# A change to a kernel

A Trainium2 kernel in raw Bass. Each change is traced through the code before it is run; then its result is given, and at the end why.

## The inputs

From the reference program:

~~~python
D_MODEL = 1024
BATCH = 1
SEQ = 512
DEPTH = 2
GRID_W = 64
CTX_LEN = 256
EPS = 1e-6
N_MOD = 6
ATTN_HEADS = 8
ATTN_KV_HEADS = 2
HEAD_DIM = 64
AXIS_DIM = HEAD_DIM // 2
ROPE_THETA = 10000.0
Q_BLOCK = 128
SSM_HEADS = 8
SSM_HEAD_DIM = 64
SSM_D_INNER = SSM_HEADS * SSM_HEAD_DIM
SSM_GROUPS = 2
SSM_STATE = 64
SSM_CONV_W = 3
SSM_CHUNK = 128
SSM_CONV_DIM = SSM_D_INNER + 2 * SSM_GROUPS * SSM_STATE
Q_DIM = ATTN_HEADS * HEAD_DIM
KV_DIM = ATTN_KV_HEADS * HEAD_DIM
IDX_K = Q_DIM
IDX_V = IDX_K + KV_DIM
IDX_Z = IDX_V + KV_DIM
IDX_XBC = IDX_Z + SSM_D_INNER
IDX_DT = IDX_XBC + SSM_CONV_DIM
IN_PROJ_DIM = IDX_DT + 2 * SSM_HEADS
MIX_OUT_DIM = Q_DIM + SSM_D_INNER
SC_CONV_W = 3
FFN_HIDDEN = -(-(8 * D_MODEL) // (3 * 256)) * 256
N_EVEN = (DEPTH + 1) // 2
N_ODD = DEPTH // 2
DEPTH_2 = 1
RWKV_HEADS = 16
RWKV_DIM = RWKV_HEADS * HEAD_DIM
DECAY_LORA = 64
AAA_LORA = 64
GATE_LORA = 160
GN_EPS = HEAD_DIM * 1e-5
DIL_GROUPS = ((128, 1), (512, 4), (2048, 16))
def setup_inputs(seed=0):
    out = dict(first_inputs(seed))
    for name, value in second_inputs(seed + 1).items():
        if name != "x":
            out[name + "_2"] = value
    return out
def setup_inputs(seed=0):
    import zlib
    import numpy as np
    out = dict(_drawn_inputs(seed))
    spreads = {}
    factors = {'ctx': 3.714,
     'hy_q_norm': 8.0,
     'hy_k_norm': 8.0,
     'hy_conv_b': 6.76,
     'hy_d_skip': 7.593,
     'hy_ssm_norm': 3.781,
     'norm_mix_g_2': 4.506,
     'w2_2': 3.586,
     'a0_2': 4.531,
     'k_k_2': 28.87,
     'k_a_2': 3.186,
     'gn_w_2': 39.382,
     'gn_b_2': 42.418,
     'norm_x_g_2': 8.0,
     'norm_mem_g_2': 8.0,
     'norm_ffn_g_2': 15.73,
     'norm_final_g_2': 7.531}
    for name, (base, spread) in spreads.items():
        noise = np.random.default_rng([zlib.crc32(name.encode()), seed]).standard_normal(out[name].shape)
        drawn = base * np.exp(spread * noise) if base else spread * noise
        out[name] = jnp.asarray(drawn.astype(out[name].dtype))
    for name, factor in factors.items():
        out[name] = (out[name] * factor).astype(out[name].dtype)
    return out
~~~

## The kernel

This version passes the check below. Parts that the changes do not touch are left out, as marked.

~~~python
from contextlib import ExitStack
import concourse.bass as bass
import numpy as np
from concourse import mybir
F32 = mybir.dt.float32
F32R = mybir.dt.float32r
ALU = mybir.AluOpType
ACT = mybir.ActivationFunctionType
AXX = mybir.AxisListType.X
AXXY = mybir.AxisListType.XY
ds = bass.ds
P = 128
D = 1024
# ... lines 14 to 17 left out
NT, NC, NA = T // P, TC // P, TA // P
BANK = 512
EPS = 1e-6
HEAD = 64
NPAIR = 4
GRID_W = 64
# ... lines 24 to 32 left out
CHUNK = 64
# ... lines 34 to 71 left out
def const_tables():
# ... lines 73 to 87 left out
    rows = np.repeat(np.arange(T // GRID_W), GRID_W).astype(f)
    cols = np.tile(np.arange(GRID_W), T // GRID_W).astype(f)
# ... lines 90 to 94 left out
    strict, incl = (sc < tc).astype(f), (sc <= tc).astype(f)
# ... lines 96 to 116 left out
    def __init__(self, sem, steps, loop=False):
        self.sem, self.steps, self.n = sem, steps.split(), len(steps.split())
        self.credit, self.at = self.n if loop else 0, 0
    def done(self, step, i=0):
        return i * self.n + (self.credit + self.steps.index(step) + 1)
# ... lines 122 to 124 left out
    def step(self, name):
        assert self.steps[self.at % self.n] == name, (name, self.steps[self.at % self.n])
        self.at += 1
        return 1
# ... lines 129 to 214 left out
def two_blocks(nc, a, consts_d, bias_d, out):
    ctx = ExitStack()
    with ctx:
        def sb(name, n, parts=P):
            return ctx.enter_context(nc.sbuf_tensor(name, [parts, n], F32))
        def sem(name):
            return ctx.enter_context(nc.semaphore(name))
        def prog(name, steps, loop=False):
            return Progress(sem(name), steps, loop)
        def cut(tensor, at, *shape):
# ... lines 225 to 229 left out
            return view.rearrange(f"p ({' '.join(names)}) -> p {' '.join(names)}", **{k: v for k, v in zip(names, shape)})
        def part(name, byte, at, *shape):
# ... lines 232 to 237 left out
        PS = ctx.enter_context(nc.psum_tensor("PS", [P, 8, BANK], F32))
        bank = [PS[:, b, :] for b in range(8)]
        def banks(b, n):
            return PS[:, b:b + n, :].rearrange("p b n -> p (b n)")
        CONST = sb("CONST", sum(CONSTS.values()))
        const, _at = {}, 0
        for _name, _n in CONSTS.items():
# ... lines 245 to 351 left out
        ring.plan("rw", RW_PAIRS - 1, [1, 1, 1, 4])
# ... lines 353 to 364 left out
        in_pe = prog("in_pe", "lead " + " ".join(f"t{m}" for m in range(12)) + " cols")
        in_act = prog("in_act", "lead silu_c silu_cc " + " ".join(f"e{m}" for m in range(12)) + " cols")
        in_dve = prog("in_dve", "eps")
        ada_zero = prog("ada_zero", "first")
        ada_ctx, ada_pe = prog("ada_ctx", "s0 s1 s2 s3", loop=True), prog("ada_pe", "first")
        blocks_pe, blocks_dve = (prog(f"blocks_{e}", " ".join(f"b{b}" for b in range(len(ADA_BLOCKS)))) for e in ("pe", "dve"))
        ada_dve = prog("ada_dve", "mod gain modc gainc")
        norm_lat, norm_ctx = NormStage(prog, "norm_lat", True), NormStage(prog, "norm_ctx", True)
        hy_act = prog("hy_act", "q0 sq0 q1 sq1 root0 k ksq root1 q2 sq2 kroot q3 sq3 root2 z0 root3")
# ... lines 374 to 377 left out
        by_step = lambda names: " ".join(names(g) for g in range(STEPS))
# ... lines 379 to 384 left out
        cv_dve = prog("cv_dve", " ".join(f"a{j} b{j} c{j}" for j in range(XBC_TILES)))
        cv_act = prog("cv_act", " ".join(f"s{j}" for j in range(XBC_TILES)))
        dt_dve = prog("dt_dve", "skip neg abs u d r ru corr pos sp dt dta acs tot wdt")
        dt_act = prog("dt_act", "aexp e l dte dcy")
        ss_pe = prog("ss_pe", " ".join(f"tx{c}" for c in range(NA)) + " tb0 tb1 cb0 cb1 acs tot")
# ... lines 390 to 395 left out
        xw_dve = prog("xw_dve", " ".join(f"x{d}{i}" for i in range(NPAIR) for d in range(2)))
        sl_dve = prog("sl_dve", "xdt0 xdt1 m0 ce0 df2 m1 ce1 df3 "
                      "f_c0 b_c1 f_0 b_3 f_1 b_2 f_2 b_1 f_3 b_0 m2 ce2 ce3 m3 h0 h1 y gy", loop=True)
        ada2_dve = prog("ada2_dve", "g1 g2 g3")
# ... lines 400 to 404 left out
        shifted_parts = "z0 " + " ".join(f"z{k + 1} l{k}" for k in range(KD - 1)) + f" l{KD - 1}"
        all_high = "".join(f" hi{k}" for k in range(KD))
# ... lines 407 to 413 left out
        sl2_dve = prog("sl2_dve", " ".join(f"w{f} v{f} a{f} b{f} c{f} y{f} x{f} l{f}" for f in range(4)), loop=True)
        one_act, one_pe = prog("one_act", " ".join(f"sq{k}" for k in range(KD)) + " root"), prog("one_pe", "ssq")
        one_dve, one_pool = prog("one_dve", "f sq eps rstd"), prog("one_pool", " ".join([f"a{k}" for k in range(1, KD - 1)] + [f"x{k}" for k in range(KD)]))
        both_act = prog("both_act", "scale")
        LEVELS = (2, 4, 8, 16, 32)
        levels = range(len(LEVELS))
        norm_mix2 = ScaleStage(prog, "norm_mix2", "rstd " + " ".join(f"n{k}" for k in range(KD)))
        rl_act = prog("rl_act", "tanh ad gd0 gd1")
        rl_dve = prog("rl_dve", "zero raw0 d0 m0 raw1 d1 m1 raw2 d2 m2")
        front = "cs t km bb rt at0 at bt kt"
        rf_pe, rf_act = prog("rf_pe", "lora kss"), prog("rf_act", "raw0 raw1 raw2 sw aa ksq kroot e1 en")
        rf_dve = prog("rf_dve", f"d1 m1 kkr d0 m0 d2 m2 nmax ninv nk {front} rk")
        rw_steps, rz_steps = {}, {}
        for steps, ahead in ((rw_steps, True), (rz_steps, False)):
            def next_pair(names):
# ... lines 429 to 438 stand in the diff
                            + " ".join(f"z{l}0 z{l}1"
                                       + (next_pair("d1 m1 kkr") if l == 0 else next_pair("d0 m0") if l == 1 else "") for l in levels)
                            + next_pair("nmax ninv nk") + "bv gt0 gt1 dh st1 rq s1 s2 s3 s4 s5 s6" + next_pair("d2 m2") + "ys yc"
                            + next_pair(front) + "grs yn yb out" + next_pair("rk"))
            steps["pool"] = " ".join(f"m{l}0 m{l}1" for l in levels)
        rw_pe, rw_act, rw_dve, rw_pool = (prog(f"rw_{e}", rw_steps[e], loop=True) for e in ("pe", "act", "dve", "pool"))
        rz_pe, rz_act, rz_dve, rz_pool = (prog(f"rz_{e}", rz_steps[e]) for e in ("pe", "act", "dve", "pool"))
        dbias_in = [sem(f"dbias_in{e}") for e in range(2)]
        dw_in, dw_used = [sem(f"dw_in{b}") for b in range(2)], [sem(f"dw_used{b}") for b in range(2)]
        dil_steps = lambda names: " ".join(names(n) for n in range(DIL_STEPS))
        dil_turns = lambda n: " ".join(f"t{n}{g}" for g in range(NG))
# ... lines 450 to 456 left out
        mp_act, mp_dve = (prog(f"mp_{e}", " ".join([f"y{k}" for k in range(KD)] + ["a0", "a1"] + [f"x{k}" for k in range(KD)])) for e in ("act", "dve"))
        mg_act = prog("mg_act", "r a hi", loop=True)
        mg_dve = prog("mg_dve", "r a sum lo", loop=True)
        norm_x2 = ScaleStage(prog, "norm_x2", " ".join(f"l{k}" for k in range(KD)) + " rstd")
        xa_steps = lambda names: " ".join(names(n) for n in range(XA_STEPS))
        ended_head = lambda n: f" o{n // 4 - 1}" if n and n % 4 == 0 else ""
        filled = lambda n, names: "".join(" " + names(*XA_UNITS[u]) for u in XA_FILL.get(n, ()) if names(*XA_UNITS[u]))
        outputs = lambda n, name: "".join(f" {name}{o}" for o in XA_OUT.get(n, ()))
# ... lines 465 to 467 left out
        xa_dve = prog("xa_dve", " ".join(f"{kind}0{j}" for kind in "qk" for j in range(XH)) + " max0 "
                      + xa_steps(lambda n: (f"max{n + 1} " if n + 1 < XA_STEPS else "") + f"inv{n} p{n}" + ended_head(n)
                                 + filled(n, lambda half, kind, j: f"{kind}{half}{j}" if kind != "v" else "") + outputs(n, "c")) + " o3")
        xa_pe = prog("xa_pe", "s0 s1 " + xa_steps(lambda n: (f"s{n + 2}" if n + 2 < XA_STEPS else "") + (f" pv{n // 4 - 1}" if n and n % 4 == 0 else "")
                                                  + "".join(f" c{o}" for o in XA_OUT.get(n, ()) if o % 2 == 0) + f" t{n}") + " pv3 d0 d1 d2 d3")
        norm_ffn2 = ScaleStage(prog, "norm_ffn2", " ".join(f"l{k}" for k in range(KD)) + " rstd")
        ff2_act = prog("ff2_act", " ".join(f"h{f} hi{f}" for f in range(KD)), loop=True)
        ff2_dve = prog("ff2_dve", " ".join(f"r{f} l{f}" for f in range(KD)) + " " + " ".join(f"d{o}" for o in range(KD)), loop=True)
# ... lines 476 to 482 left out
        XNH, XNL = part("XNH", arena_at, 0, KD, T), part("XNL", hxf_at, 0, KD, T)
        HH, HL = part("HH", arena_at, KD * T, FT, T), part("HL", arena_at, (KD + FT) * T, FT, T)
        WH, WL = part("WH", arena_at, (KD + 2 * FT) * T, 2, D), part("WL", arena_at, (KD + 2 * FT) * T + 2 * D, 2, D)
# ... lines 486 to 494 left out
        AR = t_rw(NT, 2, P)
# ... lines 496 to 498 left out
        BKT = t_rw(2, T)
        TOK = t_rw(NT, 5, P)
        GR = t_rw(8, 4, CHUNK)
        XZ, PM, MT = t_rw(2, 2, NT, CHUNK), t_rw(8, CHUNK), t_rw(8, CHUNK)
# ... lines 503 to 513 left out
        YRL, YAL = part("YRL", arena_at, 0, KD, T), part("YAL", arena_at, KD * T, 2, T)
        YAH, YRH = part("YAH", arena_at, (KD + 2) * T, 2, T), part("YRH", arena_at, (KD + 4) * T, KD, T)
        XN2H = part("XN2H", arena_at, (2 * KD + 4) * T, KD, T)
        MGH, MGL = part("MGH", arena_at, (3 * KD + 4) * T, KD, T), part("MGL", arena_at, (4 * KD + 4) * T, KD, T)
# ... lines 518 to 521 left out
        MNH, MNL = part("MNH", arena_at, (5 * KD + 4) * T, KD, TC), part("MNL", arena_at, MN_AT, KD, TC)
        OXH, OXL = part("OXH", arena_at, 0, KD, T), part("OXL", arena_at, KD * T, KD, T)
# ... lines 524 to 530 left out
        def chunk_pairs(b):
            return PS[:, b:b + 2, 0:NT * HEAD].rearrange("p c (t d) -> p t c d", d=HEAD)
# ... lines 533 to 540 left out
        def norm_act(act, st, src, sq, tokens, b, dst=None, gain=None, shift=None, ready=None, weight=None, eps=0):
# ... lines 542 to 554 left out
        def norm_act_out(act, st, dst=None, gain=None, shift=None):
# ... lines 556 to 583 left out
        def scaled_act(act, st, src, dst, gain, sq, ready, weight=None, ks=range(KD)):
# ... lines 585 to 627 left out
        def norm_dve(dve, st, src, dst, tokens, gain=None):
# ... lines 629 to 650 left out
        def unit_product(pe, name, u, i, dst, rhs, kts, start=True, stop=True, width=P, ready=None):
# ... lines 652 to 657 left out
        def split_product(pe, name, u, i, dst, hi, lo, kts, start=True, stop=True, ready=None):
# ... lines 659 to 668 left out
        def split_pair(pe, name, i, dst, st, hi, lo, apart=4):
# ... lines 670 to 695 left out
        def _(sp):
# ... lines 697 to 718 left out
            def ada_unit(n):
# ... lines 720 to 723 left out
                rows = a["ada_w"][layer].rearrange("(k p) n -> k p n", p=P)[k, :, block * D:(block + 1) * D]
                nc.sync.dma_start(AW[:, u, :], rows).then_inc(aw_in[u], 16)
# ... lines 726 to 757 left out
            for layer in range(2):
                if layer:
                    with sp.Fori(0, 2) as i:
                        for u in range(12):
                            part = (1, 2, 0)[u % 3]
                            s = ring.slot("sc_in", u)
                            sp.wait_ge(freed[s], ring.free("sc_in", u, i))
                            nc.sync.dma_start(tiles(s), w_cols(a["sc_w_in"][0], (i * 4 + (u // 3 + part * KD)) * P)).then_inc(landed[s], 16)
# ... lines 766 to 845 left out
            with sp.Fori(0, 2) as i:
                for u in range(4):
                    s = ring.slot("xa_out", u)
                    rows = a["xa_wo_2"][0].rearrange("(q k p) n -> q p k n", q=2, p=P)[ds(i, 1), :, :, 2 * u * P:2 * (u + 1) * P]
                    sp.wait_ge(freed[s], ring.free("xa_out", u, i))
                    nc.sync.dma_start(tiles(s, XH, 2 * P), rows.rearrange("q p k n -> (q p) k n")).then_inc(landed[s], 16)
# ... lines 852 to 867 left out
        def _(pool):
            start_credit(pool, "pool")
            nc.gpsimd.memset(ROWS[:, 1:NROWG, :], 0.0).then_inc(rows_clear, 1)
            nc.gpsimd.memset(ADA0, 0.0).then_inc(ada_zero.sem, ada_zero.step("first"))
# ... lines 872 to 879 left out
            for part in range(2):
                for g in range(2):
                    nc.gpsimd.dma_start(BC0[0:HEAD, part, g, :], XS[g * HEAD:(g + 1) * HEAD, 4 + part, :]).then_inc(bc_in, 16)
# ... lines 883 to 906 left out
            def level_masks(i, at, p_pe, p_dve, p_pool):
                for l in levels:
                    for e in range(2):
                        if l == 0:
                            pool.wait_ge(p_dve.sem, p_dve.done(f"g{2 + e}", at))
                            pool.wait_ge(rw_pe.sem, rw_pe.before(f"p{len(LEVELS) - 1}{e}", i))
                        else:
                            pool.wait_ge(p_pe.sem, p_pe.done(f"p{l - 1}{e}", at))
                        nc.gpsimd.tensor_tensor(MT[:, 4 * e:4 * e + 4, :], GR[:, 4 * e:4 * e + 4, 0, :],
                                                             mid(const[f"level{LEVELS[l]}"], NT), ALU.mult).then_inc(p_pool.sem, p_pool.step(f"m{l}{e}"))
# ... lines 917 to 931 left out
        def _(pe):
# ... lines 933 to 952 left out
            mm.then_inc(in_pe.sem, in_pe.step("cols"))
            norm_pe(pe, norm_lat, XN_SQ, T, 6)
            norm_pe(pe, norm_ctx, CX_SQ, TC, 5)
            pe.wait_ge(in_act.sem, in_act.done("cols"))
# ... lines 957 to 961 left out
            mm.then_inc(ada_pe.sem, ada_pe.step("first"))
# ... lines 963 to 997 left out
            pe.wait_ge(hy_act.sem, hy_act.done("ksq"))
# ... lines 999 to 1015 left out
            def scores(g):
# ... lines 1017 to 1019 left out
                halves = [slice(e * HEAD, (e + 1) * HEAD) for e in range(2)]
# ... lines 1021 to 1128 left out
            for i in range(NPAIR):
# ... lines 1130 to 1168 left out
                def inside(q):
                    d, e = divmod(q, 2)
                    h = slice(e * HEAD, (e + 1) * HEAD)
                    for c in range(NT):
                        nc.tensor.matmul(bank[5][h, c * P:(c + 1) * P], XDT[:, d, c, h], MSSD[:, q, c, :], start=(d == 0 and c == 0), stop=False)
                def border(q):
                    d, e = divmod(q, 2)
                    h = slice(e * HEAD, (e + 1) * HEAD)
                    for c in range(NT):
                        t = slice(c * P, (c + 1) * P)
# ... lines 1179 to 1205 left out
            def group_out(o, g):
# ... lines 1207 to 1211 left out
                elif g:
# ... lines 1213 to 1232 left out
            def feed_forward(layer):
                scaled_pe(pe, norm_ffn[layer], SQ_MIX2, 6)
                up, down = f"gate_up{layer}", f"down{layer}"
                with pe.Fori(0, FT // 2) as i:
                    for u in range(4):
# ... lines 1238 to 1241 left out
                        elif u > 1:
# ... lines 1243 to 1254 left out
            with pe.Fori(0, 2) as i:
                for u in range(12):
# ... lines 1257 to 1264 left out
                    elif u > 1:
# ... lines 1266 to 1274 left out
            for u, n in enumerate((P, P, GATE_LORA - P)):
# ... lines 1276 to 1284 left out
            halves = [slice(0, HEAD), slice(HEAD, P)]
            items = [(e, t) for e in range(2) for t in range(NT)]
            def decay_products(name, i, p_pe):
                s = ring.slot(name, 3)
                pe.wait_ge(landed[s], ring.arrived(name, 3, i))
                for h, b in zip(halves, (3, 4)):
# ... lines 1291 to 1302 left out
            pe.wait_ge(rf_act.sem, rf_act.done("ksq"))
# ... lines 1304 to 1311 left out
            def pair_pass(i, at, p_pe, p_act, p_dve, p_pool, ahead):
                if ahead:
                    early = lambda ks: projection(2, ks, "raw1")
# ... lines 1315 to 1318 left out
                def projection(u, ks, read):
                    s = ring.slot("rw", u)
                    if ks[0] == 0:
                        bank_read(read)
                        pe.wait_ge(landed[s], ring.arrived("rw", u, i))
# ... lines 1324 to 1341 left out
                if ahead:
# ... lines 1343 to 1347 left out
                    pe.wait_ge(one_act.sem, one_act.done("root"))
                pe.wait_ge(rw_dve.sem, rw_dve.before("kt", i))
                pe.wait_ge(rw_act.sem, rw_act.before("groot", i))
                for t in range(NT):
                    cols = slice(t * P, (t + 1) * P)
                    for n, src in enumerate((AR[:, t, 0, :], BKT[:, 0, cols], BKT[:, 1, cols], PRKV[:, 2, cols])):
                        mm = nc.tensor.transpose(bank[t][:, n * P:(n + 1) * P], src, IDENT)
                    mm.then_inc(p_pe.sem, p_pe.step(f"tr{t}"))
# ... lines 1356 to 1368 stand in the diff
                for t in range(NT):
# ... lines 1370 to 1376 stand in the diff
                for l in levels:
                    for e in range(2):
# ... lines 1379 to 1386 stand in the diff
                    if l:
                        early(range(2 * l - 2, 2 * l - 1))
                    if l == 3 and ahead:
                        pe.wait_ge(p_act.sem, p_act.done("ksq", at))
                        nc.tensor.matmul(bank[6], PAIR_ONES, YS, start=True, stop=True).then_inc(p_pe.sem, p_pe.step("kss"))
                    if l == 4:
                        if ahead:
                            pe.wait_ge(p_act.sem, p_act.done("kroot", at))
                            pe.wait_ge(rw_dve.sem, rw_dve.before("rk", i))
                        else:
                            pe.wait_ge(p_act.sem, p_act.done("akv", at))
                            pe.wait_ge(rw_dve.sem, rw_dve.before("rk", i))
                        nc.tensor.matmul(bank[6], PAIR_ONES, RK, start=True, stop=True).then_inc(p_pe.sem, p_pe.step("bonus"))
                    for e in range(2):
# ... lines 1401 to 1420 stand in the diff
                    for own in halves:
                        dst = bank[e][own, t * 2 * HEAD:(t + 1) * 2 * HEAD].rearrange("p (w d) -> p w d", w=2)
                        mm = nc.tensor.matmul(dst, XZ[own, e, 1, t, :], TOK[own, t, 0:5:4, halves[e]], start=True, stop=True)
                mm.then_inc(p_pe.sem, p_pe.step("w"))
                bank_read("raw2" if ahead else "dil")
                lora, n = W[:, ring.slot("rw", 3), :], GATE_LORA - P
                nc.tensor.matmul(bank[7], lora[:, P:2 * P], GD0, start=True, stop=False)
                nc.tensor.matmul(bank[7], lora[0:n, 2 * P:3 * P], GD1[0:n, :], start=False, stop=True).then_inc(freed[ring.slot("rw", 3)], 1)
                pe.wait_ge(p_act.sem, p_act.done("w1", at))
                quads = [(t, c, e) for t in range(NT) for c in range(2) for e in range(2)]
                for t, c, e in quads:
                    own = halves[c]
                    mm = nc.tensor.matmul(bank[4 + c][halves[e], t * HEAD:(t + 1) * HEAD], W21[own, 4 * e + t, 0, :], TOK[own, t, 1, halves[e]], start=True, stop=True)
                mm.then_inc(p_pe.sem, p_pe.step("gt"))
                for t in range(NT):
                    for c, e in ((c, e) for c in range(2) for e in range(2)):
                        own, d = halves[c], halves[e]
                        nc.tensor.matmul(bank[c][d, t * HEAD:(t + 1) * HEAD], TOK[own, t, 1, d], W21[own, 4 * e + t, 1, :], start=True, stop=False)
                    for c, e in ((c, e) for c in range(2) for e in range(2)):
                        own, d = halves[c], halves[e]
                        mm = nc.tensor.matmul(bank[c][d, t * HEAD:(t + 1) * HEAD], TOK[own, t, 2, d], TOK[own, t, 3, d], start=False, stop=True)
                mm.then_inc(p_pe.sem, p_pe.step("h"))
                for t, c, e in quads:
                    own = halves[c]
                    mm = nc.tensor.matmul(bank[2 + c][halves[e], t * CHUNK:(t + 1) * CHUNK], W21[own, 4 * e + t, 0, :], GR[own, 4 * e + t, 1, :], start=True, stop=True)
                mm.then_inc(p_pe.sem, p_pe.step("rq"))
                def inside_rows(tiles_of):
                    for t in tiles_of:
                        for c, e in ((c, e) for c in range(2) for e in range(2)):
                            own, n = halves[c], 4 * e + t
                            nc.tensor.matmul(bank[5 + c][halves[e], t * CHUNK:(t + 1) * CHUNK], W21[own, n, 1, :], GR[own, n, 1, :], start=True, stop=False)
                        for c, e in ((c, e) for c in range(2) for e in range(2)):
                            own, n = halves[c], 4 * e + t
                            mm = nc.tensor.matmul(bank[5 + c][halves[e], t * CHUNK:(t + 1) * CHUNK], TOK[own, t, 3, halves[e]], GR[own, n, 3, :], start=False, stop=True)
                    return mm
                pe.wait_ge(p_dve.sem, p_dve.done("gt1", at))
                for c in range(1, NCHUNK - 1):
# ... lines 1458 to 1463 left out
                    elif c == 2:
# ... lines 1465 to 1467 left out
                for c in range(NCHUNK):
                    for h in halves:
                        t, own = c // 2, halves[c % 2]
                        mm = nc.tensor.matmul(bank[2][h, c * CHUNK:(c + 1) * CHUNK], ST[h, c, :], RQ[h, t, own], start=True, stop=True)
                mm.then_inc(p_pe.sem, p_pe.step("y"))
                if ahead:
                    decay_products("rw", i, p_pe)
# ... lines 1475 to 1485 left out
            def scores(n):
# ... lines 1487 to 1492 left out
                for g in range(NG):
                    mm = nc.tensor.matmul(bank[g][:, 0:(qt + 1) * P], own[halves[e], g, qt * P:(qt + 1) * P], own[halves[e], NG + g, 0:(qt + 1) * P], start=True, stop=True)
# ... lines 1495 to 1503 left out
            def values(n):
# ... lines 1505 to 1509 left out
                for c in range(NT):
                    for g in range(NG):
                        mm = nc.tensor.matmul(bank[5][halves[e], c * P:T], DIL[half][:, 2 * NG + g, c * P + e * HEAD:c * P + (e + 1) * HEAD], PTD[:, g, c, c * P:T],
# ... lines 1513 to 1550 left out
            with pe.Fori(0, KD) as i:
                for u, (hi, lo, kts, parts) in enumerate(operands):
                    pe.wait_ge(mg_dve.sem, mg_dve.before("ra"[u % 2], i))
                    split_product(pe, "merge", u, i, bank[u], hi, lo, kts,
                                  ready={k: (mp_dve.sem, mp_dve.done(step)) for k, step in parts.items()}).then_inc(multiplied, 1)
# ... lines 1556 to 1575 left out
            def value_rows(u, dst):
                s, h, j = ring.slot("xa", u), splits.half("xa", u), XA_UNITS[u][2]
                pe.wait_ge(freed[s], ring.used("xa", u))
                for c in range(NC):
                    t = slice(c * P, (c + 1) * P)
                    for n in range(2):
                        k, w = 2 * j + n, slice(n * XH * P, (n + 1) * XH * P)
# ... lines 1583 to 1586 left out
            def fill(u):
# ... lines 1588 to 1598 left out
                elif (kind, j) in (("q", 1), ("k", 0)):
# ... lines 1600 to 1606 left out
            def output_part(i, o, dst, ks):
# ... lines 1608 to 1610 left out
                for k in ks:
                    w, own = slice(2 * P * k + n * P, 2 * P * k + (n + 1) * P), i * XH + k
# ... lines 1613 to 1683 left out
            def ff2_products(i, first):
                for u in range(KD):
# ... lines 1686 to 1689 left out
                    split_product(pe, "ffn2", u, i, bank[u % 4], xn2_hi, xn_lo, KD, ready=raw_parts(norm_ffn2) if first and u == 0 else None).then_inc(multiplied, 1)
# ... lines 1691 to 1730 left out
        def _(act):
# ... lines 1732 to 1748 left out
            act.wait_ge(in_pe.sem, in_pe.done("cols"))
            nc.scalar.activation(COLS[:, P:NROWG * P], bank[7][:, P:NROWG * P], ACT.Copy).then_inc(in_act.sem, in_act.step("cols"))
# ... lines 1751 to 1776 left out
            nc.scalar.activation(KSQ, banks(4, 2)[:, 0:TA], ACT.Square).then_inc(hy_act.sem, hy_act.step("ksq"))
# ... lines 1778 to 1797 left out
            for g in range(STEPS):
# ... lines 1799 to 1811 left out
                elif kind:
# ... lines 1813 to 1837 left out
            for n, (b, w) in enumerate(((6, 4), (0, 2))):
# ... lines 1839 to 1880 left out
            act.wait_ge(ada2_dve.sem, ada2_dve.done("g3"))
# ... lines 1882 to 1901 left out
            def raw(name, u, i, b, p_act):
                act.wait_ge(freed[ring.slot(name, u)], ring.used(name, u, i))
                nc.scalar.activation(RAW[:, u, 1:T + 1], bank[b], ACT.Copy).then_inc(p_act.sem, p_act.step(f"raw{u}"))
# ... lines 1905 to 1907 left out
            def key_squares(at, p_act, p_dve):
                act.wait_ge(p_dve.sem, p_dve.done("kkr", at))
                nc.scalar.activation(YS, KR, ACT.Square).then_inc(p_act.sem, p_act.step("ksq"))
# ... lines 1911 to 1918 left out
            for u in range(3):
                raw("rw_first", u, 0, u, rf_act)
# ... lines 1921 to 1929 left out
            def pair_pass(i, at, p_pe, p_act, p_dve, ahead):
                if ahead:
                    raw("rw", 0, i, 7, p_act)
                else:
                    dilated_out(7, 4, p_act, "dila")
                for t in range(NT):
                    act.wait_ge(p_pe.sem, p_pe.done(f"tr{t}", at))
                    nc.scalar.activation(TOK[:, t, 0:4, :].rearrange("p w d -> p (w d)"), bank[t], ACT.Copy).then_inc(p_act.sem, p_act.step(f"tr{t}"))
                for l in levels:
                    for e in range(2):
                        act.wait_ge(p_pe.sem, p_pe.done(f"p{l}{e}", at))
# ... lines 1941 to 1950 stand in the diff
                    if l == 3 and ahead:
                        key_root(at, p_act, p_pe)
                if ahead:
                    raw("rw", 2, i, 7, p_act)
                else:
                    dilated_out(8, 5, p_act, "dil")
                act.wait_ge(p_pe.sem, p_pe.done("w", at))
                for e in range(2):
                    nc.scalar.activation(W21[:, 4 * e:4 * e + 4, :, :].rearrange("p n w d -> p (n w d)"), bank[e], ACT.Copy).then_inc(p_act.sem, p_act.step(f"w{e}"))
                act.wait_ge(freed[ring.slot("rw", 3)], ring.free("rw", 3, i))
                nc.scalar.activation(GG, bank[7], ACT.Copy).then_inc(p_act.sem, p_act.step("gg"))
                act.wait_ge(p_pe.sem, p_pe.done("yp", at))
                nc.scalar.activation(YP.rearrange("p (t c d) -> p t c d", c=2, d=CHUNK), chunk_pairs(5), ACT.Copy).then_inc(p_act.sem, p_act.step("yp"))
                if ahead:
# ... lines 1965 to 1967 left out
                if ahead:
# ... lines 1969 to 2012 left out
            with act.Fori(0, KD) as i:
                for u, (step, dst) in enumerate((("r", SGR), ("a", SGA))):
# ... lines 2015 to 2039 left out
            def head_out(m):
                act.wait_ge(xa_pe.sem, xa_pe.done(f"pv{m}"))
                ins = nc.scalar.activation(OXH[:, 2 * m:2 * m + 2, :], PS[:, 2:4, :], ACT.Copy)
# ... lines 2043 to 2078 left out
        def _(dve):
# ... lines 2080 to 2092 left out
            dve.wait_ge(ada_zero.sem, ada_zero.done("first"))
            for block, name in enumerate(("ada_shift", "ada_scale")):
# ... lines 2095 to 2104 left out
            dve.wait_ge(in_act.sem, in_act.done("cols"))
            dve.wait_ge(ada_pe.sem, ada_pe.done("first"))
# ... lines 2107 to 2273 left out
            for i in range(NPAIR):
# ... lines 2275 to 2292 left out
                def rows(q):
# ... lines 2294 to 2352 left out
            for n, (at, name, k) in enumerate(((32, "norm_ffn", 0), (N_MOD + 8, "norm_mix", KD), (N_MOD + 32, "norm_ffn", KD))):
# ... lines 2354 to 2356 left out
            dve.wait_ge(ada2_dve.sem, ada2_dve.done("g3"))
# ... lines 2358 to 2364 left out
            def feed_forward(layer):
                shifted_dve(dve, norm_ffn[layer], MOD[:, layer * N_MOD + 24:layer * N_MOD + 32])
                up, down = f"gate_up{layer}", f"down{layer}"
                def hidden_pair(i, first=False):
                    for f in range(2):
                        if first and f == 0:
# ... lines 2371 to 2374 left out
                        if not (first and f == 0):
# ... lines 2376 to 2390 left out
                def down_pass(i, ahead):
                    for u in range(12):
                        f, at = divmod(u, 3)
                        if at < 2 and u + 2 < 12 + ahead:
                            split_unit(dve, down, u + 2, i)
                        if at == 2:
# ... lines 2397 to 2402 left out
                            if u + 2 < 12 + ahead:
# ... lines 2404 to 2418 left out
            for i in range(2):
                for f in range(4):
# ... lines 2421 to 2432 left out
                    for w, (step, before) in enumerate((("a", "v"), ("b", "a"), ("c", "b"))):
# ... lines 2434 to 2469 left out
            for u in range(3):
# ... lines 2471 to 2473 left out
                tt(RAW[0:n, u, 1:T + 1], bank[5 + u][0:n, :], RSTD[0:n, 0:T], ALU.mult).then_inc(rl_dve.sem, rl_dve.step(f"raw{u}"))
                dve.wait_ge(rl_dve.sem, rl_dve.done(f"raw{u}"))
# ... lines 2476 to 2478 left out
            chunks = lambda ap: ap.rearrange("p (c t) -> p c t", t=CHUNK)
# ... lines 2480 to 2482 left out
            two = lambda ap: ap.rearrange("p (n h t) -> p n h t", h=2, t=CHUNK)
            def shift_mix(u, pair, at, p_act, p_dve):
                dve.wait_ge(p_act.sem, p_act.done(f"raw{u}", at))
# ... lines 2486 to 2498 left out
            def decayed(pair, at, p_act, p_dve):
# ... lines 2500 to 2509 left out
                tt(AR[:, :, 1, :], r.rearrange("p (n t) -> p n t", t=P), E1.rearrange("p (n t) -> p n t", t=P), ALU.mult).then_inc(p_dve.sem, p_dve.step("rt"))
                decayed_a = AR[:, :, 0, :].rearrange("p n (h t) -> p n h t", t=CHUNK)
                nc.vector.tensor_copy(decayed_a[:, :, :, 0:1], two(NK)[:, :, :, 0:1]).then_inc(p_dve.sem, p_dve.step("at0"))
                tt(decayed_a[:, :, :, 1:CHUNK], two(NK)[:, :, :, 1:CHUNK], two(E1)[:, :, :, 0:CHUNK - 1], ALU.mult).then_inc(p_dve.sem, p_dve.step("at"))
                tt(BKT[:, 0, :], BB, EN, ALU.mult).then_inc(p_dve.sem, p_dve.step("bt"))
                tt(BKT[:, 1, :], KM, EN, ALU.mult).then_inc(p_dve.sem, p_dve.step("kt"))
# ... lines 2516 to 2524 left out
            dve.wait_ge(one_act.sem, one_act.done("root"))
            nc.vector.reciprocal(YR[:, 2, :], YR[:, 1, :]).then_inc(one_dve.sem, one_dve.step("rstd"))
            def pair_pass(i, at, p_pe, p_act, p_dve, ahead):
                for n, (tp, e) in enumerate(((0, 0), (0, 1), (1, 0), (1, 1))):
                    dve.wait_ge(p_pe.sem, p_pe.done(f"g{tp}", at))
                    own = slice(4 * e + 2 * tp, 4 * e + 2 * tp + 2)
                    tt(GR[:, own, :, :].rearrange("p n w t -> p n (w t)"), bank[(4, 5, 6, 0)[n]].rearrange("p (n t) -> p n t", n=2),
                       mid(const["gram_mask"], 2), ALU.mult).then_inc(p_dve.sem, p_dve.step(f"g{n}"))
# ... lines 2533 to 2541 stand in the diff
                tt(zs, zs, both("ident2"), ALU.add).then_inc(p_dve.sem, p_dve.step("zi"))
                for l in levels:
# ... lines 2544 to 2552 stand in the diff
                    if l == 1 and ahead:
                        shift_mix(0, i + 1, at, p_act, p_dve)
                if ahead:
                    key_norm(at, p_act, p_dve)
                    dve.wait_ge(p_dve.sem, p_dve.done("nk", at))
                dve.wait_ge(p_pe.sem, p_pe.done("bonus", at))
                tt(BV, bank[6], v, ALU.mult).then_inc(p_dve.sem, p_dve.step("bv"))
                dve.wait_ge(p_pe.sem, p_pe.done("gt", at))
                for e in range(2):
                    h = slice(e * HEAD, (e + 1) * HEAD)
# ... lines 2563 to 2565 left out
                tt(DH.rearrange("p (t c) d -> p t c d", c=2), chunk_pairs(0),
                        chunks(E1)[:, :, CHUNK - 1:CHUNK].broadcast_to([P, NCHUNK, HEAD]).rearrange("p (t c) d -> p t c d", c=2), ALU.mult).then_inc(p_dve.sem, p_dve.step("dh"))
# ... lines 2568 to 2571 left out
                tt(by_chunk(RQ), chunk_pairs(2), by_chunk(AR[:, :, 1, :]), ALU.add).then_inc(p_dve.sem, p_dve.step("rq"))
                for c in range(1, NCHUNK - 1):
                    dve.wait_ge(p_pe.sem, p_pe.done(f"s{c}", at))
                    stt(ST[:, c + 1, :], bank[4][:, c * HEAD:(c + 1) * HEAD], E1[:, (c + 1) * CHUNK - 1:(c + 1) * CHUNK], DH[:, c, :],
                             ALU.mult, ALU.add).then_inc(p_dve.sem, p_dve.step(f"s{c}"))
                if ahead:
# ... lines 2578 to 2583 left out
                if ahead:
# ... lines 2585 to 2594 left out
                if ahead:
# ... lines 2596 to 2600 left out
            def biased(n):
# ... lines 2602 to 2607 left out
                stt(own(n), PS[:, 0:NG, 0:w], HEAD ** -0.5, DBIAS[:, e, :, T - w:T], ALU.mult, ALU.add).then_inc(dl_dve.sem, dl_dve.step(f"b{n}"))
# ... lines 2609 to 2680 left out
            def head_low(m):
                dve.wait_ge(xa_act.sem, xa_act.done(f"o{m}"))
                tt(OXL[:, 2 * m:2 * m + 2, :], PS[:, 2:4, :], OXH[:, 2 * m:2 * m + 2, :], ALU.subtract).then_inc(xa_dve.sem, xa_dve.step(f"o{m}"))
# ... lines 2684 to 2692 left out
            for n in range(XA_STEPS):
# ... lines 2694 to 2702 left out
                for u in XA_FILL.get(n, ()):
                    if XA_UNITS[u][1] == "k":
                        key(u)
                    elif XA_UNITS[u][1] == "q":
# ... lines 2707 to 2728 left out
            def ff2_pass(i, ahead, first=False):
                for f in range(KD):
                    split_unit(dve, "ffn2", f + 2, i)
                    if first and f == 0:
# ... lines 2733 to 2737 left out
                for o in range(KD):
                    if o + 2 < KD + ahead:
# ... lines 2740 to 2764 left out
~~~

## The check

Each version is built for the chip and then run in the instruction-level simulator with its race detector on. The run must end, and the outputs must be finite and agree with the reference within bounds. A version can fail by a data race, a semaphore race, a deadlock, NaN or inf, wrong values, a read of memory that it has not written, or a refusal by the build. The simulator fills memory that was never written with NaN and refuses most reads of bytes that still belong to an earlier tile.

## Change 1, to the kernel above

~~~diff
--- before.py
+++ after.py
@@ -429,10 +429,10 @@
                 return f" {names} " if ahead else " "
             steps["pe"] = ("tr0 tr1 tr2 tr3 g0 g1 ab "
                            + " ".join(f"p{l}0 p{l}1" + (next_pair("kss") if l == 3 else " bonus " if l == 4 else " ") + f"xz{l}0 xz{l}1"
-                                      + (" akv" if l == 0 else "") for l in levels)
+                                      for l in levels)
                            + " w gt h rq s1 s2 yp s3 s4 s5 s6 y" + next_pair("lora") + "mean var")
             steps["act"] = (("raw0" if ahead else "dila") + " tr0 tr1 tr2 tr3 "
-                            + " ".join(f"pm{l}0 pm{l}1" + (next_pair("raw1") + "akv" if l == 0 else next_pair("ksq") if l == 1
+                            + " ".join(f"pm{l}0 pm{l}1" + (next_pair("raw1") if l == 0 else " akv" + next_pair("ksq") if l == 1
                                                            else next_pair("kroot") if l == 3 else "") for l in levels)
                             + (" raw2 " if ahead else " dil ") + "w0 w1 gg yp" + next_pair("sw aa") + "csq" + next_pair("dil e1 en") + "groot")
             steps["dve"] = ("g0 g1 g2 g3 xa za xi zi "
@@ -1356,13 +1356,19 @@
                 for t in range(NT):
                     if t == 2:
                         pe.wait_ge(p_act.sem, p_act.done("tr0", at))
-                    for w in range(2):
+                    for part in ("strict", "rows", "keys"):
                         for e, h in enumerate(halves):
                             for c, own in enumerate(halves):
                                 cols = slice(t * P + c * CHUNK, t * P + (c + 1) * CHUNK)
-                                at_col = (t % 2) * 4 * CHUNK + w * 2 * CHUNK
-                                dst = bank[(4, 5, 6, 0)[2 * (t // 2) + e]][own, at_col:at_col + 2 * CHUNK]
-                                mm = nc.tensor.matmul(dst.rearrange("p (w t) -> p w t", w=2), BKT[h, w, cols], AR[h, t, :, own], start=True, stop=True)
+                                at_col = (t % 2) * 4 * CHUNK + ("strict", "rows", "keys").index(part) * CHUNK
+                                gram = bank[(4, 5, 6, 0)[2 * (t // 2) + e]]
+                                if part == "strict":
+                                    mm = nc.tensor.matmul(gram[halves[1 - c], at_col:at_col + CHUNK], BKT[h, 0, cols], AR[h, t, 0, own], start=True, stop=True)
+                                elif part == "rows":
+                                    mm = nc.tensor.matmul(gram[own, at_col:at_col + CHUNK], BKT[h, 0, cols], AR[h, t, 1, own], start=True, stop=True)
+                                else:
+                                    dst = gram[own, at_col:at_col + 2 * CHUNK].rearrange("p (w t) -> p w t", w=2)
+                                    mm = nc.tensor.matmul(dst, BKT[h, 1, cols], AR[h, t, :, own], start=True, stop=True)
                     if t % 2:
                         mm.then_inc(p_pe.sem, p_pe.step(f"g{t // 2}"))
                 pe.wait_ge(p_act.sem, p_act.done("tr2", at))
@@ -1370,7 +1376,11 @@
                     for e, h in enumerate(halves):
                         for c, own in enumerate(halves):
                             cols = slice(t * P + c * CHUNK, t * P + (c + 1) * CHUNK)
-                            mm = nc.tensor.matmul(bank[1 + e][own, t * CHUNK:(t + 1) * CHUNK], AR[h, t, 0, own], BKT[h, 0, cols], start=True, stop=True)
+                            nc.tensor.matmul(bank[1 + e][halves[1 - c], t * CHUNK:(t + 1) * CHUNK], AR[h, t, 0, own], BKT[h, 0, cols], start=True, stop=True)
+                    for e, h in enumerate(halves):
+                        for c, own in enumerate(halves):
+                            cols = slice(t * P + c * CHUNK, t * P + (c + 1) * CHUNK)
+                            mm = nc.tensor.matmul(bank[1 + e][own, (NT + t) * CHUNK:(NT + t + 1) * CHUNK], BKT[h, 0, cols], AR[h, t, 0, own], start=True, stop=True)
                 mm.then_inc(p_pe.sem, p_pe.step("ab"))
                 if ahead:
                     projection(1, range(0, 5), "raw0")
@@ -1379,8 +1389,12 @@
                         pe.wait_ge(p_pool.sem, p_pool.done(f"m{l}{e}", at))
                         pe.wait_ge(p_dve.sem, p_dve.done(f"z{l - 1}{e}" if l else "xi", at))
                         for t in range(NT):
-                            for own in halves:
-                                mm = nc.tensor.matmul(bank[e][own, t * CHUNK:(t + 1) * CHUNK], MT[own, 4 * e + t, :], XZ[own, e, 0, t, :], start=True, stop=True)
+                            n = 4 * e + t
+                            for c, own in enumerate(halves):
+                                far = halves[1 - c]
+                                mm = nc.tensor.matmul(bank[e][own, t * CHUNK:(t + 1) * CHUNK], MT[far, n, :], XZ[far, e, 0, t, :], start=True, stop=True)
+                                if l == 1:
+                                    mm = nc.tensor.matmul(bank[6][own, n * HEAD:(n + 1) * HEAD], GR[own, n, 2, :], TOK[own, t, 3, halves[e]], start=True, stop=True)
                         mm.then_inc(p_pe.sem, p_pe.step(f"p{l}{e}"))
                     if l == 0 and ahead:
                         projection(1, range(5, KD), "raw0")
@@ -1401,20 +1415,16 @@
                         pe.wait_ge(p_act.sem, p_act.done(f"pm{l}{e}", at))
                         pe.wait_ge(p_dve.sem, p_dve.done(f"z{l - 1}{e}" if l else "zi", at))
                         for t in range(NT):
-                            n, cols = 4 * e + t, slice(t * CHUNK, (t + 1) * CHUNK)
+                            n = 4 * e + t
+                            cols = slice(n * CHUNK, (n + 1) * CHUNK)
+                            for c, own in enumerate(halves):
+                                if l < len(LEVELS) - 1:
+                                    nc.tensor.matmul(bank[2][halves[1 - c], cols], XZ[own, e, 1, t, :], PM[own, n, :], start=True, stop=True)
                             for own in halves:
-                                if l < len(LEVELS) - 1:
-                                    nc.tensor.matmul(bank[2 + e][own, cols], XZ[own, e, 1, t, :], PM[own, n, :], start=True, stop=True)
-                            for own in halves:
-                                mm = nc.tensor.matmul(bank[2 + e][own, NT * CHUNK + t * CHUNK:][:, 0:CHUNK], PM[own, n, :], XZ[own, e, 1, t, :], start=True, stop=True)
+                                mm = nc.tensor.matmul(bank[3][own, cols], PM[own, n, :], XZ[own, e, 1, t, :], start=True, stop=True)
                         mm.then_inc(p_pe.sem, p_pe.step(f"xz{l}{e}"))
                     if l:
                         early(range(2 * l - 1, 2 * l))
-                    if l == 0:
-                        for n, (e, t) in enumerate(items):
-                            for own in halves:
-                                mm = nc.tensor.matmul(bank[6][own, n * HEAD:(n + 1) * HEAD], GR[own, n, 2, :], TOK[own, t, 3, halves[e]], start=True, stop=True)
-                        mm.then_inc(p_pe.sem, p_pe.step("akv"))
                 pe.wait_ge(p_act.sem, p_act.done("akv", at))
                 pe.wait_ge(p_dve.sem, p_dve.done(f"z{len(LEVELS) - 1}1", at))
                 for n, (e, t) in enumerate(items):
@@ -1941,10 +1951,10 @@
                         if l:
                             act.wait_ge(p_pe.sem, p_pe.done(f"xz{l - 1}{e}", at))
                         nc.scalar.activation(PM[:, 4 * e:4 * e + 4, :].rearrange("p n t -> p (n t)"), bank[e][:, 0:NT * CHUNK], ACT.Copy).then_inc(p_act.sem, p_act.step(f"pm{l}{e}"))
-                    if l == 0:
-                        if ahead:
-                            raw("rw", 1, i, 7, p_act)
-                        act.wait_ge(p_pe.sem, p_pe.done("akv", at))
+                    if l == 0 and ahead:
+                        raw("rw", 1, i, 7, p_act)
+                    if l == 1:
+                        act.wait_ge(p_pe.sem, p_pe.done("p11", at))
                         nc.scalar.activation(TOK[:, :, 4, :].rearrange("p t (e d) -> p t e d", e=2), bank[6].rearrange("p (e t d) -> p t e d", e=2, t=NT), ACT.Copy).then_inc(p_act.sem, p_act.step("akv"))
                     if l == 1 and ahead:
                         key_squares(at, p_act, p_dve)
@@ -2533,9 +2543,8 @@
                 both = lambda name: const[name].unsqueeze(1).unsqueeze(1).broadcast_to([P, 2, NT, CHUNK])
                 xs, zs = XZ[:, :, 0, :, :], XZ[:, :, 1, :, :]
                 dve.wait_ge(p_pe.sem, p_pe.done("ab", at))
-                dve.wait_ge(p_dve.sem, p_dve.done("g3", at))
                 tt(xs, PS[:, 1:3, 0:NT * CHUNK].rearrange("p e (t d) -> p e t d", t=NT), both("level1_t"), ALU.mult).then_inc(p_dve.sem, p_dve.step("xa"))
-                tt(zs, GR[:, :, 0, :].rearrange("p (e t) d -> p e t d", e=2), both("level1"), ALU.mult).then_inc(p_dve.sem, p_dve.step("za"))
+                tt(zs, PS[:, 1:3, NT * CHUNK:2 * NT * CHUNK].rearrange("p e (t d) -> p e t d", t=NT), both("level1"), ALU.mult).then_inc(p_dve.sem, p_dve.step("za"))
                 dve.wait_ge(p_dve.sem, p_dve.done("xa", at))
                 tt(xs, xs, both("ident2"), ALU.add).then_inc(p_dve.sem, p_dve.step("xi"))
                 dve.wait_ge(p_dve.sem, p_dve.done("za", at))
@@ -2544,9 +2553,9 @@
                     for e in range(2):
                         dve.wait_ge(p_pe.sem, p_pe.done(f"xz{l}{e}", at))
                         dve.wait_ge(p_dve.sem, p_dve.done(f"z{l - 1}{e}" if l else "zi", at))
-                        new = slice(0 if l < len(LEVELS) - 1 else NT * CHUNK, 2 * NT * CHUNK)
-                        own = XZ[:, e, :, :, :].rearrange("p w t d -> p (w t d)")[:, new]
-                        tt(own, own, bank[2 + e][:, new], ALU.add).then_inc(p_dve.sem, p_dve.step(f"z{l}{e}"))
+                        first = 0 if l < len(LEVELS) - 1 else 1
+                        own = XZ[:, e, first:2, :, :].rearrange("p w t d -> p w (t d)")
+                        tt(own, own, PS[:, 2 + first:4, e * NT * CHUNK:(e + 1) * NT * CHUNK], ALU.add).then_inc(p_dve.sem, p_dve.step(f"z{l}{e}"))
                     if l == 0 and ahead:
                         shift_mix(1, i + 1, at, p_act, p_dve)
                         key_scaled(i + 1, at, p_dve)
~~~

### Trace

1. The hunks, in order.
- Step lists: PE loses "akv"; ACT's "akv" moves behind `pm11`.
- Gram: three parts; "strict" (slot 0) goes to `halves[1 - c]` of banks 4, 5, 6, 0.
- "ab": the x product goes to the far half of banks 1, 2; a new product fills their columns 256 to 511.
- p level: `MT` and `XZ[.., 0]` are read from `far`; the bank 6 "akv" matmuls move into l == 1.
- xz level: x updates go to bank 2 (far half), z updates to bank 3; e picks the columns.
- ACT: the bank 6 copy waits on `p11`.
- DVE: the `g3` wait goes; `zs` comes from PSUM; the level update reads `PS[:, 2 + first:4, ...]`.

2. Step order. PE now issues p00 p01 xz00 xz01 p10 p11 xz10 xz11, as its string lists. ACT with ahead issues pm00 pm01 raw1 pm10 pm11 akv ksq; the string gives "raw1", then " akv" and "ksq". Without ahead: pm10 pm11 akv. The assert in `step` holds for both.

3. Gram columns. For t = 0: strict 0 to 63, rows 64 to 127, keys 128 to 255; for t = 1 the same plus 256. The old layout was w = 0 at 0 to 127 and w = 1 at 128 to 255, so slots match. Slot 0 of chunk c now sits on the other half; c = 0, 1 cover all 128 partitions. Every matmul has start and stop, so none accumulates. Printed readers of slot 0 were Pool's `MT` and `za`; `za` no longer reads `GR`. `mid(const["gram_mask"], 2)` must be equal on both halves: each half held a 64×64 chunk block indexed locally, which requires that. The table lines are left out.

4. Values through the levels. x of chunk c lands on far; `MT` of chunk c is on far; `matmul(bank[e][own], MT[far], XZ[far, e, 0])` puts P on own, with both operands on the same partitions. The x update `XZ[own, e, 1]`ᵀ·`PM[own]` goes to `halves[1 - c]`, where x lives. z comes from `BKT[h, 0]`ᵀ·`AR[h, t, 0, own]` on own, the strict Gram before `gram_mask`; `level1` selects strict entries for the triangular inverse, so the mask adds nothing if it is 1 there. For e = 1, l = 0 DVE reads `PS[:, 2:4, 256:512]`, shape [128, 2, 256], matching `own`; for l = 4 it reads `PS[:, 3:4, ...]`. One PSUM input each. The arithmetic is consistent.

5. Removed wait `g3`. It guarded the `GR` read in `za`, which is gone. Does PE's new `GR[own, n, 2]` read at l = 1 still follow g0 to g3? PE waited on Pool's `m0e`, which waited on `g{2 + e}`; DVE's semaphore counts in queue order, so g3 includes g0 to g2. Covered by `m01`, before p01.

6. Bank 6 "akv". The earlier reader is DVE g2 (n = 2, bank 6), covered through `m00`. ACT copies after `p11`, which sits on the last akv matmul. The next writer with ahead is `kss`, behind `ksq`, which ACT issues after akv; without ahead `bonus` waits on "akv". Is there a cycle? ACT's `p11` wait needs PE's `m11` and `z01`, neither of which needs akv. None.

7. Banks 1 and 2, upper columns. `za` reads columns 256 to 511 after "ab". Does `p01`, writing bank 1 columns 0 to 255, overlap it? For l = 0 PE waits on `xi`; the DVE order is xa za xi, so the count includes za. xz00 waits on `zi`. The earlier ACT read `tr1`/`tr2` is closed by `pe.wait_ge(... "tr2")` before "ab".

8. Banks 2 and 3 shared by both e. Before the change e = 0 used bank 2 and e = 1 bank 3. Now, at l = 0:
- PE xz00 writes bank 2 and bank 3, columns 0 to 255, all partitions, and increments `xz00`.
- DVE `z00` waits on `xz00` and `zi`, then reads `PS[:, 2:4, 0:256]`.
- PE xz01 waits on `pm01` and `zi` only, then writes banks 2 and 3, columns 256 to 511, on all four quadrants.

Does either wait order xz01 after z00? `zi` comes before z00 in DVE's list. `pm01` needs `p01`, which needs `m01` and `xi`; none depends on z00, since z00 itself follows xz00, issued after p01. So PE writes the bank while DVE reads it, with nothing between them. The Trainium skill, "PSUM — Partial Sum Buffer", states that two engines on one bank × quadrant collide even at disjoint columns, and that guards must be by bank, not address. This is an unordered PSUM bank conflict.

9. Middle and last trips. At l = 2, xz21 waits on `pm21` and `z11`; DVE's next instruction z20 reads banks 2, 3 unordered against it. The reverse case: xz20 waits on `z10`, while z11 reads columns 256 to 511. xz20 follows p21 in PE order, and p21 waited on `z11`, which closes that one. At l = 4 only bank 3 is used: xz41 writes columns 256 to 511 while z40 reads 0 to 255. The conflict recurs at every level of every pair.

10. Row tiles inside TensorE. In the p level, c = 0 reads rows 64 to 127 and writes partitions 0 to 63; c = 1 the opposite. The quadrants differ. In the Gram, bank depends on e, which fixes the row tile h, so each bank sees one row tile. In xz, bank 2 partitions 64 to 127 come only from rows 0 to 63, bank 3 partitions 0 to 63 only from rows 0 to 63. Bank 6 takes own rows to own partitions. No two row tiles share a bank × quadrant within these groups. Bank 2 in "ab" is written from row tile 64 on all partitions, but the `zi` wait separates it from xz00.

11. Space and operands. No SBUF tensor is added; output starts are 0 or 64, widths 64 or 128, inside one bank. Nothing for the build to refuse.

12. Weighing. Step lists, values and cycles close. The one fault is step 8: PE's xz01 writes into banks 2 and 3 with no order against DVE's z00 read of the same banks and quadrants, first met at l = 0 of the first pair and lacking order on every schedule. The bytes are disjoint, so a pass would need a detector that tracks bytes only; the check counts a bank conflict as a race. The forecast is a data race.

Verdict before the run: it fails with a data race (chance of passing: 17 in 100).

### Result

The version failed with a data race.

~~~text
PsumBankConflict: PSUM bank conflict (core 0): DVE READ(PS) and the earlier PE WRITE(PS) both use PSUM bank 2, partitions 0-31, and nothing orders them: the earlier instruction is PE instruction #5150 and engine DVE is only synchronized with PE instructions through #5136.
Prior Instruction I-4475 :  PE Matmult out=[dt.float32@PS_set+1472:[[4096, 64], [1, 64]]] in=[dt.float32@ARENA_set+2024387:[[31296, 64], [1, 64]], dt.float32@ARENA_set+2023875:[[31296, 64], [1, 64]]] start_tensor_calc=True stop_tensor_calc=True tile_size=(64, 64) tile_position=(64, 0) 
Current Instruction I-15819 : DVE TensorTensor wait:S[rw_dve]>=R[DVE_tmp_15816] out=[dt.float32@ARENA_set+19971:[[31296, 128], [1, 512]]] in=[dt.float32@ARENA_set+19971:[[31296, 128], [1, 512]], dt.float32@PS_set+1024:[[4096, 128], [512, 2], [1, 256]]] op=AluOpType.add  update:S[rw_dve]++1
~~~

## Trying a fix

Step 8 found it, with step 9's repeats. PE #5150 writes PS+1472, bank 2 column 448: `xz{l}1`, t = 3, c = 1. I-15819 reads columns 0 to 255 of banks 2 and 3: `z{l}0`. PE must wait for `z{l}0`; separate banks per e would mix row tiles.

~~~diff
--- before.py
+++ after.py
@@ -1414,5 +1414,5 @@
                     for e in range(2):
                         pe.wait_ge(p_act.sem, p_act.done(f"pm{l}{e}", at))
-                        pe.wait_ge(p_dve.sem, p_dve.done(f"z{l - 1}{e}" if l else "zi", at))
+                        pe.wait_ge(p_dve.sem, p_dve.done(f"z{l}0" if e else f"z{l - 1}0" if l else "zi", at))
                         for t in range(NT):
                             n = 4 * e + t
~~~

Every `xz{l}1` write now follows the `z{l}0` read, and DVE's order makes that count include `z{l - 1}1` and `zi`. In the other direction, `p{l}1` still waits for `z{l - 1}1` before `xz{l}0`. No cycle appears: `z{l}0` needs only `xz{l}0` and earlier work. Step lists and values are unchanged. The remaining risk is a second fault hidden by the first, in the mirrored layout, the left-out mask tables or the moved bank 6 products. Chance of passing: 85 in 100.

The patched version passed the check.

The pass confirms that the wait on `z{l}0` orders the pair and brings no deadlock; it was run in the simulator, not on a chip. The patch cures the fault, keeps the whole change and gives up the overlap of `xz{l}1` with `z{l}0`. The try's "separate banks per e would mix row tiles" is too broad: that holds for one bank per e, not for separate x and z banks for each e. That would be another place to mend if two more banks are free there, which the printed lines do not settle.

## Why change 1 failed

The deciding rule is in the Trainium skill, "PSUM — Partial Sum Buffer": two engines on one bank × quadrant collide even at disjoint columns. Before the change, `bank[2 + e]` kept PE's products for e = 1 out of the bank that DVE was reading for e = 0. On a chip, an overlap raises `PSUM_COLLISION` and can corrupt the read (not run).

The trace in hindsight. Step 8 decided it, and the run bears it out. Step 9 has one slip against the code: z20 is DVE's next instruction after z11 only without `ahead`, since with it `shift_mix(0, ...)` issues d0 and m0 between them; the conflict is unchanged. Steps 3 and 4 rested on the left-out tables `gram_mask` and `level1`, step 4 with the guess "if it is 1 there". The patched version keeps the far-half layout, the PSUM source of `zs`, the removed `g3` wait, the moved bank 6 matmuls and the e = 1 read of columns 256 to 511, so in the simulator its pass bears out the conclusions of steps 2 to 7 together, none of them tested alone. The message does not name the level, so "first met at l = 0" stays likely. The trace named no second fault, and none showed.

To carry over. When a change moves outputs that had separate PSUM banks into different columns of one bank, check that every access of one engine to that bank × quadrant is ordered, directly or through other waits, against the other engine's accesses to it, in both directions. Disjoint columns in one bank × quadrant do not separate two engines.
